# A change to a kernel

A Trainium2 kernel in raw Bass. Each change is traced through the code before it is run; then its result is given, and at the end why.

## The inputs

From the reference program:

~~~python
D_MODEL = 1024
BATCH = 1
SEQ = 256
DEPTH = 1
CHUNK = 64
D_POOL = D_MODEL // 2
POOL_WINDOWS = (2, 4, 8, 16)
POOL_GROUPS = len(POOL_WINDOWS)
POOL_GROUP_DIM = D_POOL // POOL_GROUPS
D_CONV = D_MODEL // 2
CONV_WIDTH = 3
D_IN = D_POOL + 3 * D_CONV + 2 * D_MODEL
N_KEYS = 128
N_EXPERTS = N_KEYS * N_KEYS
PEER_HEADS = 8
PEER_QUERY_DIM = 256
PEER_HALF = PEER_QUERY_DIM // 2
PEER_TOPK = 16
PEER_TOKEN_BLOCK = 128
RMS_EPS = 1e-6
A_HEADS = 8
A_HEAD_DIM = 128
IDX_HEADS = 8
IDX_DIM = 64
TOPK_MAX = 256
Q_BLOCK = 128
REL_BUCKETS = 32
REL_MAX_DIST = 128
B_HEADS = 8
B_HEAD_DIM = D_MODEL // B_HEADS
B_CHUNK = 64
C_HEADS = 4
C_QK_DIM = 256
C_V_DIM = 512
C_CHUNK = 128
N_GROUPS = 4
EXPERTS_PER_GROUP = 8
N_EXPERTS_2 = N_GROUPS * EXPERTS_PER_GROUP
EXPERT_TOPK = 2
D_EXPERT = 512
EPS = 1e-6
A_WIDTH = A_HEADS * A_HEAD_DIM
B_WIDTH = B_HEADS * B_HEAD_DIM
C_QK_WIDTH = C_HEADS * C_QK_DIM
C_V_WIDTH = C_HEADS * C_V_DIM
N_IN = sum(IN_SPLITS)
_drawn_inputs = setup_inputs
def setup_inputs(seed=0):
    out = dict(first_inputs(seed))
    for name, value in second_inputs(seed + 1).items():
        if name != "x":
            out[name + "_2"] = value
    return out
def setup_inputs(seed=0):
    import zlib
    import numpy as np
    out = dict(_drawn_inputs(seed))
    spreads = {}
    factors = {'pool_scale': 2.871,
     'rel_bias_2': 2.79,
     'norm2_g_2': 3.129,
     'hgrn_norm_g_2': 8.0,
     'router_group_b_2': 8.0,
     'router_expert_b_2': 8.0}
    for name, (base, spread) in spreads.items():
        noise = np.random.default_rng([zlib.crc32(name.encode()), seed]).standard_normal(out[name].shape)
        drawn = base * np.exp(spread * noise) if base else spread * noise
        out[name] = jnp.asarray(drawn.astype(out[name].dtype))
    for name, factor in factors.items():
        out[name] = (out[name] * factor).astype(out[name].dtype)
    return out
~~~

## The kernel

This version passes the check below. Parts that the changes do not touch are left out, as marked.

~~~python
from contextlib import ExitStack
import numpy as np
import concourse.bass as bass
from concourse import mybir
F32 = mybir.dt.float32
F32R = mybir.dt.float32r
U32 = mybir.dt.uint32
I32 = mybir.dt.int32
ALU = mybir.AluOpType
ACT = mybir.ActivationFunctionType
AX = mybir.AxisListType
# ... lines 12 to 18 stand in the diff
ATT_SCALE = float(128) ** -0.5
C_ID, C_IOTA = 0, 128
# ... lines 21 to 23 left out
class Queue:
# ... lines 25 to 27 left out
    def wait(self, *tokens):
        for t in tokens:
# ... lines 30 to 35 left out
            if self.met.get(sem.name, 0) < value:
                self.met[sem.name] = value
                self.ops.append(lambda e, s=sem, v=value: e.wait_ge(s, v))
    def last(self):
        return (self.sem, self.count) if self.count else None
    def do(self, fn, *tokens):
        if self.linked:
            self.wait(self.last())
        self.wait(*tokens)
        self.count += 1
        self.ops.append(lambda e: fn(e).then_inc(self.sem, 1))
        return (self.sem, self.count)
    def plain(self, fn, *tokens):
        self.wait(*tokens)
        self.ops.append(fn)
    def dma(self, group, fn, *tokens):
        self.wait(*tokens)
        group.count += 16
        self.ops.append(lambda e: fn(e).then_inc(group.sem, 16))
        return (group.sem, group.count)
# ... lines 56 to 58 left out
class Chunk:
    def __init__(self, n, src, cols, sems):
        self.n, self.src, self.cols, self.slot = n, src, cols, n % RING
        self.tok = (sems[n % RING], 16 * (n // RING + 1))
        self.done = None
class Bank:
    def __init__(self, ap):
        self.ap, self.free = ap, None
class Part:
    def __init__(self, chunk, view, last, eng):
        self.chunk, self.view, self.last, self.eng = chunk, view, last, eng
class Splitter:
    def __init__(self, T, A, chunk, bufs):
        self.T, self.A, self.chunk, self.bufs = T, A, chunk, bufs
        self.free = [None] * len(bufs)
        self.parts, self.taken, self.made = [], 0, 0
    def expect(self, src, engines, cut):
        c = self.chunk(src)
        c.done = []
        for q in range(4):
            if cut == "cols":
                v = c.ap.rearrange("p (k n) -> p k n", k=8)[:, :, q * 128:q * 128 + 128]
            else:
                v = c.ap[:, q * 1024:q * 1024 + 1024]
            self.parts.append(Part(c, v, q == 3, engines[q % len(engines)]))
# ... lines 84 to 97 left out
        p.tok = p.eng.do(lambda e: e.tensor_tensor(lo, p.view, hi.bitcast(F32), ALU.subtract), a, p.chunk.tok,
                         self.free[i])
        p.chunk.done = [a, p.tok] + p.chunk.done[:3]
    def give(self, p, token):
        self.free[self.parts.index(p) % PARTS] = token
def free_dims(ap, *dims):
    return bass.AP(tensor=ap.tensor, offset=ap.offset, ap=[list(ap.ap[0])] + [list(d) for d in dims])
def build(nc, a, out):
    ctx = ExitStack()
    with ctx:
        def sb(name, n, dt=F32):
            return ctx.enter_context(nc.sbuf_tensor(name, [P, n], dt))
        def sem(name):
# ... lines 111 to 117 stand in the diff
        mod_d = nc.dram_tensor("mod_scratch", [6, 1024], F32, kind="Internal").ap()
        rr_d = nc.dram_tensor("rr_scratch", [8, 512], F32, kind="Internal").ap()
        ring_sems = [sem(f"s_ring{i}") for i in range(RING)]
        V = Queue(sem("s_dve"), True)
        A = Queue(sem("s_act"), True)
        G = Queue(sem("s_pool"), True)
        T = Queue(sem("s_pe"), False)
        def group(name):
            return Group(sem("d_" + name))
        chunks = []
        def chunk(src, cols=4096):
            c = Chunk(len(chunks), src, cols, ring_sems)
            chunks.append(c)
            c.ap = ring[c.slot][:, 0:cols]
            return c
        usable = list(range(8))
        turn = [0]
        def bank():
            b = banks[usable[turn[0] % len(usable)]]
            turn[0] += 1
            return b
        scopes = [ExitStack()]
        names = [0]
        def ar(n, dt=F32):
            names[0] += 1
            return scopes[-1].enter_context(nc.sbuf_tensor(f"t{names[0]}", [P, n], dt))[:, :]
        def inner():
            scopes.append(ExitStack())
# ... lines 146 to 154 left out
        def r3(ap, n):
            return ap.rearrange("p (a b) -> p a b", a=n)
        def mm(o, l, r, start, stop):
            return lambda e: e.matmul(o, l, r, start=start, stop=stop)
        x = r3(x_t[:, :], 2)
        ident = cid[:, C_ID:C_ID + 128]
        iota = cid[:, C_IOTA:C_IOTA + 16]
        g_c = group("const")
# ... lines 163 to 168 stand in the diff
        cvw = ar(12)
        A.dma(g_c, lambda e: e.dma_start(pgw, a["pgw"]))
        A.dma(g_c, lambda e: e.dma_start(invc, a["cst"][:, C_INV:C_INV + 1024]))
        A.dma(g_c, lambda e: e.dma_start(pcs, a["pcs"]))
        A.dma(g_c, lambda e: e.dma_start(cvw, a["cvw"]))
        def row_load(q, grp, i, src, *toks):
# ... lines 175 to 192 stand in the diff
            V.do(lambda e: e.reciprocal(r, sq), *toks)
# ... lines 194 to 236 left out
        def proj_t(sp, rhs, evac, *toks):
            xh, xl = rhs
            for half in range(2):
                b = bank()
                for j in range(2):
                    p = sp.take()
                    o = b.ap[:, j * 256:j * 256 + 256]
                    for k in range(8):
                        T.plain(mm(o, p.lo[:, k, :], xh[:, k, :], k == 0, False), p.tok, b.free, *toks)
                    for k in range(8):
                        T.plain(mm(o, p.hi[:, k, :], xl[:, k, :], False, False))
                    for k in range(8):
                        f = mm(o, p.hi[:, k, :], xh[:, k, :], False, k == 7)
                        if k == 7:
                            t = T.do(f)
                        else:
                            T.plain(f)
                    sp.give(p, t)
                    if j == 1:
                        b.free = evac(half, b.ap, t)
                    yield
        def proj_n(sp, lhs, evac, *toks):
            xh, xl = lhs
            bs = [bank(), bank()]
            for q in range(4):
# ... lines 262 to 274 left out
                sp.give(p, ts[1])
                if q == 3:
# ... lines 277 to 285 stand in the diff
                b = bank()
                for k in range(nk):
                    f = mm(b.ap, lhs[:, k, tt * 128:tt * 128 + 128], w[:, k, :], k == 0, k == nk - 1)
                    if k == nk - 1:
                        t = T.do(f)
                    else:
                        T.plain(f, c.tok, b.free, *toks)
                b.free = evac(tt, b.ap, t)
            c.done = t
        hT = (r3(ar(2048, F32R), 8), r3(ar(2048, F32R), 8))
        hN_f = ar(2048)
        hN = r3(hN_f, 2)
# ... lines 298 to 300 left out
        zb, zv, aT, bT = (r3(ar(1024), 4) for _ in range(4))
        pf, cy = r3(pf_f, 4), zv
# ... lines 303 to 327 stand in the diff
            V.do(lambda e, lv=lv, d=d, lo=lo: e.tensor_tensor(
                pp[lv + 1][:, :, lo:272], pp[lv][:, lv > 0:, lo:272], pp[lv][:, lv > 0:, lo - d:272 - d], ALU.add),
# ... lines 330 to 357 left out
        sg = r3(hN_f, 8)
# ... lines 359 to 362 left out
                    def evac(half, ps, t, n=n):
                        k = A.do(lambda e: e.activation(dst[:, 4 * n + 2 * half:4 * n + 2 * half + 2, :], r3(ps, 2),
                                                        ACT.Sigmoid), t, free)
                        got.append(k)
                        return k
                    yield from proj_t(sp, hT, evac, *toks)
            return got, make()
        def branch(c, tmp, kts, blks, sgs, tsg, m0, first, *toks):
# ... lines 371 to 382 left out
            else:
                b.free = V.do(lambda e: e.tensor_tensor(tmp, sgs, r3(b.ap[:, :], 2), ALU.mult), t, tsg)
                k = V.do(lambda e: e.tensor_tensor(m_, m_, tmp, ALU.add))
            return t, k
# ... lines 387 to 393 stand in the diff
                                lambda blk, w=w, rhs=rhs: [(w[:, k, blk * 128:blk * 128 + 128], rhs[:, k, :])
# ... lines 395 to 400 stand in the diff
                return V.do(lambda e: e.tensor_tensor(x[:, tt, n * 512:n * 512 + 512],
                                                      x[:, tt, n * 512:n * 512 + 512], ps, ALU.add), t)
# ... lines 403 to 416 stand in the diff
        topf = ar(512).rearrange("p (t h k) -> p t h k", t=2, h=16)
        cand = ar(2048)
        oh = cand
        junk = cand[:, 0:1024]
        fs = ar(256)
        fp = ar(256).bitcast(U32)
        fa = ar(256).bitcast(U32)
# ... lines 424 to 433 stand in the diff
        hT = (r3(ar(2048, F32R), 8), r3(ar(2048, F32R), 8))
        sp = Splitter(T, A, chunk, split_bufs())
        for n in range(4):
            sp.expect(a["w_q"][n], [G, V], "cols")
# ... lines 438 to 450 stand in the diff
                k = copy_out(half, qT[:, 4 * n + 2 * half:4 * n + 2 * half + 2, :], r3(ps, 2), t)
                t_q.append(k)
                return k
# ... lines 454 to 457 left out
        for tt in range(2):
            for q in range(4):
                b = bank()
                for j in range(4):
# ... lines 462 to 465 left out
                    else:
                        T.plain(f, c.tok, b.free, t_q)
                t_s[tt, q] = b.free = A.do(lambda e, tt=tt, q=q, b=b: e.activation(
# ... lines 469 to 475 stand in the diff
        tops_f, topi_f, topf_f = flat(tops), flat(topi), flat(topf)
        t_idx = {}
        def picks(tt):
# ... lines 479 to 522 left out
            def expo():
                k = A.do(lambda e: e.activation(wts[:, fr], wts[:, fr], ACT.Exp), V.last())
                V.do(lambda e: e.tensor_reduce(sm[:, s0:s0 + 8], w3, AX.X, ALU.add), k)
            steps.append(expo)
# ... lines 527 to 551 stand in the diff
            s = ng[0] % NGB
# ... lines 553 to 557 left out
        def dots(c0):
            for col in range(c0, c0 + 2):
                gather(col)
                s, t = got[col]
                V.do(lambda e, s=s, col=col, hN=hN: e.tensor_tensor_reduce(
                    out=gb[s][:, 0:1024], in0=gb[s][:, 0:1024], in1=hN[:, col // 128, :], scale=1.0, scalar=0.0,
# ... lines 564 to 574 stand in the diff
                 got["act", c0])
            for col in range(c0, c0 + 2):
                s = got[col][0]
# ... lines 578 to 603 stand in the diff
        def run_t(dst, n, toks_out, fn=ACT.Copy):
            def evac(half, ps, t):
                d = dst[:, 4 * n + 2 * half:4 * n + 2 * half + 2, :]
                k = A.do(lambda e: e.activation(d, r3(ps, 2), fn), t)
                toks_out.append(k)
                return k
            return proj_t(sp, hT, evac, ht)
        def run_n(dst, n, toks_out):
            def evac(tt, ps, t):
                d = dst[:, tt, n * 512:n * 512 + 512]
                k = A.do(lambda e: e.activation(d, ps, ACT.Copy), t)
                toks_out.append(k)
                return k
            return proj_n(sp, hT, evac, ht)
        def run_silu(dst, toks_out, free, fix=None):
            def evac(tt, ps, t):
                d = dst[tt]
                k = A.do(lambda e: e.activation(d, ps, ACT.Sigmoid), t, free)
                k = V.do(lambda e: e.tensor_tensor(d, d, ps, ALU.mult), k)
                k2 = V.do(lambda e: e.tensor_tensor(r3(d, 4), r3(d, 4), fix, ALU.mult)) if fix is not None else k
                toks_out.append(k2)
                return k
# ... lines 626 to 637 left out
        GV, GG = [G, V], [G]
        wa, wb, wc = a["w_branch_a_2"], a["w_branch_b_2"], a["w_branch_c_2"]
        raw = wire([("t", w2[4], GV)] + [("t", w2[n], GG) for n in range(4)] + [("n", w2[5], GG), ("n", w2[6], GG)]
                   + [("t", w2[27], GG), ("t", w2[28], GV)] + [("raw", wa[n], "a") for n in range(2)]
                   + [("t", w2[n], GV) for n in (9, 10, 7, 8)] + [("n", w2[n], GV) for n in (11, 12)]
                   + [("n", w2[n], GG) for n in (13, 14)] + [("t", w2[n], GG) for n in (29, 30)]
                   + [("raw", wb[n], "b") for n in range(2)]
                   + [("t", w2[n], GV) for n in range(15, 19)]
# ... lines 646 to 648 left out
        def merge(cks, oT, nk, first, toks, t_sg):
            for n in range(2):
# ... lines 651 to 658 left out
                for c in cs_:
                    c.done = t
# ... lines 661 to 666 stand in the diff
        ikE, ikO = ar(256), ar(256)
# ... lines 668 to 684 left out
        ht = transposes_split(r3(hold, 2), hT[0], hT[1], 8, t_hold)
# ... lines 686 to 689 left out
        b.free = A.do(lambda e, b=b: e.activation(rrs[0:8, :], b.ap[0:8, :], ACT.Copy), t)
# ... lines 691 to 696 left out
        for tt in range(2):
            n = 128 * (tt + 1)
            for h in range(8):
                t_rev = A.dma(g_rev, lambda e, tt=tt, n=n, h=h: e.dma_start(
# ... lines 701 to 706 stand in the diff
        for k in range(8):
# ... lines 708 to 715 left out
        A.do(lambda e, b=b: e.activation(ikE[0:64, :], b.ap[0:64, 0:256], ACT.Copy), t, z1)
        b.free = t_ik = A.do(lambda e, b=b: e.activation(ikO[64:128, :], b.ap[64:128, 0:256], ACT.Copy), t, z2)
        b = bank()
        for tt in range(2):
# ... lines 720 to 729 left out
        b.free = t_iw = V.do(lambda e, b=b: e.tensor_scalar(iw, r3(b.ap[:, 0:16], 2), IDX_SCALE, None, ALU.mult), t)
        for tt in range(2):
# ... lines 732 to 765 left out
        for tt in range(2):
# ... lines 767 to 777 left out
        for tt in range(2):
# ... lines 779 to 802 left out
        for tt in range(2):
# ... lines 804 to 814 left out
        for tt in range(2):
# ... lines 816 to 842 left out
        t_m = merge(raw["a"], oaT, 8, True, t_oa, t_sg)
        toks = barrier()
# ... lines 845 to 851 left out
        masks = ar(8 * 128).bitcast(I32)
# ... lines 853 to 859 stand in the diff
        t_gb = A.dma(g_b, lambda e: e.dma_start(hg, a["hgrn_norm_g_2"][0, :].partition_broadcast(P)))
# ... lines 861 to 863 left out
        G.do(lambda e, E=E: e.memset(E, 1.0))
# ... lines 865 to 875 left out
        V.do(lambda e, bk=bk: e.tensor_tensor(b3(bk), b3(bk), om_b, ALU.mult), t_bf)
        V.do(lambda e, bk=bk: e.tensor_tensor(b3(bk), b3(bk), lb_b, ALU.add))
        t_f = V.do(lambda e, bl=bl, bk=bk: e.tensor_scalar(bl, bk, 2.0 ** -63, None, ALU.max))
        V.do(lambda e, bk=bk: e.tensor_scalar(bk, bk, -1.0, 1.0, ALU.mult, ALU.add))
# ... lines 880 to 947 left out
        V.do(lambda e, E=E, Gt=Gt, bk=bk: e.tensor_tensor(hv(Gt, 0), hv(E, 0), hv(bk, 0), ALU.mult), k, t_mm)
# ... lines 949 to 966 left out
        for tt in range(2):
# ... lines 968 to 982 left out
        V.do(lambda e, sqj=sqj, bq=bq: e.tensor_tensor(sqj, bq, bq, ALU.mult), t_on)
        h_ss, h_ms, h_sq, h_r, h_t = (sst[:, 16 * i:16 * i + 16] for i in range(5))
        V.do(lambda e, sqj=sqj: e.tensor_reduce(h_ss, r3(sqj, 16), AX.X, ALU.add))
        t_e = V.do(lambda e: e.tensor_scalar(h_ms, h_ss, 1.0 / 128, 1e-6, ALU.mult, ALU.add))
        for _ in filler:
# ... lines 988 to 990 left out
        V.do(lambda e, bq=bq: e.tensor_tensor(r3(bq, 16), r3(bq, 16), free_dims(h_r, [1, 16], [0, 128]), ALU.mult))
# ... lines 992 to 994 left out
        t_m = merge(raw["b"], obT, 8, False, t_ob, t_sg)
        toks = barrier()
# ... lines 997 to 1000 left out
        rt1, rt2 = ar(1024), ar(1024)
# ... lines 1002 to 1015 left out
        for src in (cq, ck_):
# ... lines 1017 to 1031 left out
        turned = None
# ... lines 1033 to 1058 left out
        for h in range(4):
# ... lines 1060 to 1083 left out
            t_oc += transposes(oc[i], ocT[:, 4 * h:4 * h + 4, :], 4, k)
            oc_free[i] = T.last()
# ... lines 1086 to 1105 stand in the diff
        lg = ar(72)
        sc4 = ar(96)
        s8 = ar(200)
# ... lines 1109 to 1112 left out
        sel = ar(1024)
        selT = ar(1024)
        xg = (r3(ar(4096, F32R), 8), r3(ar(4096, F32R), 8))
        gsel = ar(32)
        sgb = [ar(512) for _ in range(2)]
        hge = [ar(512) for _ in range(2)]
        hgT = [(r3(ar(512, F32R), 4), r3(ar(512, F32R), 4)) for _ in range(2)]
        bufs = split_bufs()
# ... lines 1121 to 1134 stand in the diff
            for k in range(8):
# ... lines 1136 to 1141 left out
        b.free = V.do(lambda e, b=b: e.tensor_tensor(lg3, r3(b.ap[:, 0:72], 2), free_dims(rbb, [0, 2], [1, 36]), ALU.add), t, t_go)
        gl = lg3[:, :, 0:4]
        vv = lambda o, n: free_dims(sc4[:, o:o + 1], [n, 2], [1, n])
        vb = lambda o, n: free_dims(sc4[:, o:o + 1], [1, 2], [0, n])
        gsum, gp = sc4[:, 2:4], sc4[:, 4:6]
        eqg, ohg = vv(8, 4), vv(16, 4)
        def first_one(dst, src, mx_o, n, tmp_o):
            V.do(lambda e: e.tensor_reduce(sc4[:, mx_o:mx_o + 2], src, AX.X, ALU.max))
            V.do(lambda e: e.tensor_tensor(dst, src, vb(mx_o, n), ALU.is_equal))
            rank = free_dims(iota[:, 0:1], [0, 2], [1, n])
            V.do(lambda e: e.scalar_tensor_tensor(out=dst, in0=rank, scalar=-16.0, in1=dst, op0=ALU.add, op1=ALU.mult))
            V.do(lambda e: e.tensor_reduce(sc4[:, tmp_o:tmp_o + 2], dst, AX.X, ALU.min))
            return V.do(lambda e: e.tensor_tensor(dst, dst, vb(tmp_o, n), ALU.is_equal))
# ... lines 1155 to 1162 left out
        V.do(lambda e, b=b: e.tensor_scalar(pos[:, 0:8], b.ap[:, 0:8], 1.0, None, ALU.add), t)
        V.do(lambda e: e.tensor_tensor(pos[:, 0:8], pos[:, 0:8], sc4[:, 16:24], ALU.mult))
# ... lines 1165 to 1196 stand in the diff
                    t_sel = V.do(lambda e, g=g, tt=tt: e.tensor_scalar(
# ... lines 1198 to 1202 left out
            for k in range(8):
# ... lines 1204 to 1206 left out
                q = A.do(lambda e, k=k, b=b: e.activation(xg[0][:, k, :], b.ap, ACT.Copy), t)
# ... lines 1208 to 1245 stand in the diff
                        for kk in range(2):
                            k, w = 2 * q + kk, slice(kk * 512, kk * 512 + 512)
                            T.plain(mm(b.ap, xg[0][:, k, rows], p.hi[:, w], k == 0, False), p.tok, b.free, t_xg)
                            T.plain(mm(b.ap, xg[1][:, k, rows], p.hi[:, w], False, False))
                            f = mm(b.ap, xg[0][:, k, rows], p.lo[:, w], False, k == 7)
                            if kk:
                                t = T.do(f)
                            else:
                                T.plain(f)
                        sp.give(p, t)
                    got.append((b, t))
                (bg_, tg), (bu_, tu) = got
# ... lines 1258 to 1266 stand in the diff
                                                         hge[ex % 2][:, j * 128:j * 128 + 128], ident))
                    if j == 3:
                        done["t", ex] = T.do(f)
                    else:
# ... lines 1271 to 1278 stand in the diff
                        yb = y[g % 2][n]
# ... lines 1280 to 1295 left out
            def back(g):
                for tt in range(2):
                    for n in range(2):
# ... lines 1299 to 1318 stand in the diff
            T2, V2, A2 = (Queue(sem(f"s_{n}{p}"), n != "pe") for n in ("pe", "dve", "act"))
            for q in (T2, V2, A2):
                q.wait(*marks)
            sems2 = [sem(f"s_ring{i}_{p}") for i in range(RING)]
            more = []
            def chunk2(src, more=more, sems2=sems2):
                c = Chunk(len(more), src, 4096, sems2)
# ... lines 1326 to 1334 left out
            for q in (T2, V2, A2):
                q.wait(T2.last(), V2.last(), A2.last())
            rest.append((p, T2, V2, A2, more, marks))
# ... lines 1338 to 1344 stand in the diff
        block = ctx.enter_context(nc.Block())
        def run(e, ops):
            for f in ops:
                if isinstance(f, tuple):
                    p, inner = f
# ... lines 1350 to 1354 left out
        def load(e, cs, before):
            for c in cs:
# ... lines 1357 to 1363 left out
                e.dma_start(ring[c.slot][:, 0:c.cols], c.src).then_inc(c.tok[0], 16)
# ... lines 1365 to 1399 left out
    rel = np.maximum(255 - np.arange(512), 0)
# ... lines 1401 to 1419 left out
    def cols(w, cw=512):
# ... lines 1421 to 1427 left out
    aq, ak, av, iq, ik, iw, bq, bf, bi, bg, cq, ck, cv, cg, ga, gb, gc = (
        w2[:, offs[n]:offs[n + 1]] for n in range(17))
# ... lines 1430 to 1467 left out
~~~

## The check

Each version is built for the chip and then run in the instruction-level simulator with its race detector on. The run must end, and the outputs must be finite and agree with the reference within bounds. A version can fail by a data race, a semaphore race, a deadlock, NaN or inf, wrong values, a read of memory that it has not written, or a refusal by the build. The simulator fills memory that was never written with NaN and refuses most reads of bytes that still belong to an earlier tile.

## Change 1, to the kernel above

~~~diff
--- before.py
+++ after.py
@@ -12,7 +12,7 @@
 P = 128
 RING = 3
 PARTS = 4
-NGB = 6
+NGB = 9
 CAP = 128
 BIG = 3.0e38
 IDX_SCALE = float(512) ** -0.5
@@ -111,7 +111,7 @@
             return ctx.enter_context(nc.semaphore(name))
         ring = [sb(f"ring{i}", 4096) for i in range(RING)]
         x_t = sb("x", 2048)
-        grow = [sb(f"g{i}", 1024) for i in range(3)]
+        grow = [sb(f"g{i}", 1024) for i in range(4)]
         cid = sb("cid", 144)
         st = sb("st", 64)
         banks = [Bank(ctx.enter_context(nc.psum_tensor(f"ps{i}", [P, 512], F32))[:, :]) for i in range(8)]
@@ -163,6 +163,8 @@
         A.dma(g_c, lambda e: e.dma_start(x, a["x"].rearrange("b (t p) d -> p (b t) d", p=P)))
         A.dma(g_c, lambda e: e.dma_start(cid[:, :], a["cst"][:, 0:144]))
         inner()
+        hold = ar(2048)
+        inner()
         pgw = ar(512)
         invc = ar(1024)
         pcs = ar(4)
@@ -175,18 +177,23 @@
             return q.dma(grp, lambda e: e.dma_start(grow[i][:, :], src.partition_broadcast(P)), *toks)
         row_load(A, g_c, 0, a["g_mix"][0, :])
         row_load(A, g_c, 1, a["g_ffn"][0, :])
-        c_tok = row_load(A, g_c, 2, a["g_final"])
-        def rmsnorm(src, g, dst, junk, cols, *toks):
-            ss, ms, sq, r, t = (st[:, 2 * i:2 * i + 2] for i in range(5))
-            for tt in range(2):
+        cs, csg, one = ar(8), ar(8), ar(1)
+        adab = ar(512)
+        row_load(A, g_c, 2, a["g_final"])
+        A.dma(g_c, lambda e: e.dma_start(cs, a["c_2"]))
+        c_tok = A.dma(g_c, lambda e: e.dma_start(adab[0:12, :], a["ada_b_2"].rearrange("o (n c) -> (o n) c", n=12)))
+        def rmsnorm(src, g, dst, junk, cols, *toks, tiles=(0, 1)):
+            first, end = tiles[0], tiles[-1] + 1
+            ss, (ms, sq, r, t) = st[:, 0:2], (st[:, 2 * i + first:2 * i + end] for i in range(1, 5))
+            for tt in tiles:
                 s = A.do(lambda e, tt=tt: e.activation(junk, src[:, tt, :], ACT.Square,
                                                        accum_out=ss[:, tt:tt + 1]), *toks)
-            m = V.do(lambda e: e.tensor_scalar(ms, ss, 1.0 / cols, 1e-6, ALU.mult, ALU.add), s)
+            m = V.do(lambda e: e.tensor_scalar(ms, ss[:, first:end], 1.0 / cols, 1e-6, ALU.mult, ALU.add), s)
             s = A.do(lambda e: e.activation(sq, ms, ACT.Sqrt), m)
             inv_sqrt(r, sq, ms, t, s)
-            for tt in range(2):
+            for tt in tiles:
                 k = V.do(lambda e, tt=tt: e.scalar_tensor_tensor(
-                    out=dst[:, tt, :], in0=src[:, tt, :], scalar=r[:, tt:tt + 1], in1=g,
+                    out=dst[:, tt, :], in0=src[:, tt, :], scalar=st[:, 6 + tt:7 + tt], in1=g,
                     op0=ALU.mult, op1=ALU.mult), *toks)
             return k
         def inv_sqrt(r, sq, ms, t, *toks):
@@ -277,9 +284,9 @@
                     for tt in range(2):
                         bs[tt].free = evac(tt, bs[tt].ap, ts[tt])
                 yield
-        def go(gen):
+        def go(gen, beside=lambda: None):
             for _ in gen:
-                pass
+                beside()
         def proj_n32(c, lhs, nk, evac, *toks):
             w = r3(c.ap, nk)
             for tt in range(2):
@@ -303,25 +310,74 @@
         mT = r3(ar(2048), 8)
         tmp = r3(ar(512), 2)
         sp = Splitter(T, A, chunk, split_bufs())
-        for n in range(4):
+        msum = [ar(512) for _ in range(2)]
+        modr = [ar(512) for _ in range(2)]
+        c_ada = []
+        def ada_chunk():
+            c_ada.append(chunk(a["ada_w_2"][len(c_ada)]))
+        for n in range(6):
             sp.expect(a["w_in"][n], [G, V], "cols")
-        sp.expect(a["w_in"][4], [G, V], "cols")
-        sp.expect(a["w_in"][5], [G, V], "cols")
+            ada_chunk()
         c_wbp = chunk(a["wbp"])
-        sp.expect(a["w_in"][6], [G, V], "cols")
-        sp.expect(a["w_in"][7], [G, V], "cols")
+        for n in range(6, 8):
+            sp.expect(a["w_in"][n], [G, V], "cols")
+            ada_chunk()
         c_wbc = chunk(a["wbc"])
-        c_wo = [chunk(a["w_out"][n]) for n in range(2)]
+        ada_chunk()
+        ada_chunk()
+        c_wo = []
+        for n in range(2):
+            c_wo.append(chunk(a["w_out"][n]))
+            ada_chunk()
+        t_ones = G.do(lambda e: e.memset(one, 1.0))
         z1 = G.do(lambda e: e.memset(pp[0][:, :, 0:16], 0.0))
         z2 = G.do(lambda e: e.memset(cu[:, :, 0:2], 0.0))
         ht = transposes_split(hN, hT[0], hT[1], 8, rmsnorm(x, grow[0][:, :], hN, pf_f, 1024, c_tok))
+        k = A.do(lambda e: e.activation(csg, cs, ACT.Sigmoid), c_tok)
+        t_cs = V.do(lambda e: e.tensor_tensor(csg, csg, cs, ALU.mult), k)
+        g_md = [group(f"mod{i}") for i in range(2)]
+        t_om = [None, None]
+        def modulation():
+            t_am = [None, None]
+            ended = []
+            def summed(n, i):
+                b = bank()
+                T.plain(mm(b.ap[0:1, :], one, msum[i], True, False), c_ada[n].done, b.free, t_ones)
+                t_am[i] = T.do(mm(b.ap[0:1, :], ident[0:12, n:n + 1], adab[0:12, :], False, True))
+                return b
+            def stored(n, i, b):
+                b.free = A.do(lambda e: e.activation(modr[i][0:1, :], b.ap[0:1, :], ACT.Copy), t_am[i], t_om[i])
+                t_om[i] = A.dma(g_md[i], lambda e: e.dma_start(
+                    mod_d[n // 2:n // 2 + 1, n % 2 * 512:n % 2 * 512 + 512], modr[i][0:1, :]), b.free)
+            for n, c in enumerate(c_ada):
+                i, w = n % 2, r3(c.ap, 8)
+                V.do(lambda e, i=i, w=w: e.tensor_scalar(msum[i], w[:, 0, :], csg[:, 0:1], None, ALU.mult),
+                     c.tok, t_cs, t_am[i])
+                yield
+                for k in range(1, 8):
+                    c.done = V.do(lambda e, i=i, w=w, k=k: e.scalar_tensor_tensor(
+                        out=msum[i], in0=w[:, k, :], scalar=csg[:, k:k + 1], in1=msum[i], op0=ALU.mult, op1=ALU.add))
+                    if n and k == 3:
+                        ended.append(summed(n - 1, 1 - i))
+                    if n and k == 6:
+                        stored(n - 1, 1 - i, ended.pop())
+                    yield
+            yield
+            yield
+            b = summed(11, 1)
+            yield
+            stored(11, 1, b)
+        ada = modulation()
+        def pour(n=2):
+            for _ in range(n):
+                next(ada, None)
         pre = {}
         for name, dst, off in (("p", pp[0], 16), ("c", cu, 2), ("b", zb, 0), ("v", zv, 0)):
             def evac(half, ps, t, dst=dst, off=off, name=name):
                 k = copy_out(1, dst[:, 2 * half:2 * half + 2, off:off + 256], r3(ps, 2), t)
                 pre.setdefault(name, []).append(k)
                 return k
-            go(proj_t(sp, hT, evac, ht))
+            go(proj_t(sp, hT, evac, ht), pour)
         for lv in range(4):
             d = 1 << lv
             lo = 2 * d - 1
@@ -387,7 +443,7 @@
         t_m = None
         for br, (c, rhs, toks) in enumerate(((c_wbp, aT, t_a), (c_wbc, bT, t_b))):
             t_sg, make = gates(sp, sg, t_m)
-            go(make)
+            go(make, pour)
             w = r3(c.ap, 4)
             for q in range(4):
                 t, t_m = branch(c.tok, tmp,
@@ -395,6 +451,8 @@
                                                            for k in range(4)],
                                 (2 * q, 2 * q + 1), sg[:, 2 * q:2 * q + 2, :], t_sg[q],
                                 2 * q, br == 0, toks)
+                if br:
+                    pour(4)
             c.done = t
         def add_x(tt, n):
             def f(ps, t):
@@ -403,14 +461,18 @@
             return f
         for n in range(2):
             proj_n32(c_wo[n], mT, 8, lambda tt, ps, t, n=n: add_x(tt, n)(ps, t), t_m)
+            pour(8)
+        pour(100)
+        t_md = list(t_om)
         barrier()
         leave()
         inner()
-        hN = r3(ar(2048), 2)
+        hN = r3(hold, 2)
         idx_u = ar(256).bitcast(U32)
         wts = ar(256)
         act = ar(256)
-        S = ar(2 * 16 * 128).rearrange("p (t h k) -> p t h k", t=2, h=16)
+        S_f = ar(2 * 16 * 128)
+        S = S_f.rearrange("p (t h k) -> p t h k", t=2, h=16)
         S2 = ar(256)
         tops = ar(512).rearrange("p (t h k) -> p t h k", t=2, h=16)
         topi = ar(512).bitcast(U32).rearrange("p (t h k) -> p t h k", t=2, h=16)
@@ -424,10 +486,6 @@
         faf = ar(256)
         ab = [ar(256) for _ in range(2)]
         sm = ar(64)
-        cs = ar(8)
-        csg = ar(8)
-        adab = [ar(512) for _ in range(2)]
-        modr = [ar(512) for _ in range(2)]
         qT_f = ar(4096)
         qT = r3(qT_f, 16)
         inner()
@@ -438,13 +496,6 @@
         gbs = [group(f"gb{i}") for i in range(NGB)]
         t_h2 = rmsnorm(x, grow[1][:, :], hN, junk, 1024)
         ht = transposes_split(hN, hT[0], hT[1], 8, t_h2)
-        g_m = group("mod")
-        g_ab = [group(f"adab{i}") for i in range(2)]
-        g_md = [group(f"mod{i}") for i in range(2)]
-        t_cm = A.dma(g_m, lambda e: e.dma_start(cs, a["c_2"]))
-        z = [G.do(lambda e, i=i: e.memset(adab[i], 0.0)) for i in range(2)]
-        k = A.do(lambda e: e.activation(csg, cs, ACT.Sigmoid), t_cm)
-        t_cs = V.do(lambda e: e.tensor_tensor(csg, csg, cs, ALU.mult), k)
         t_q = []
         for n in range(4):
             def evac(half, ps, t, n=n):
@@ -469,7 +520,7 @@
                     S[:, tt, 4 * q:4 * q + 4, :], r3(b.ap[:, :], 4), ACT.Copy), t)
         c.done = t_qT = t
         leave()
-        gb = [qT_f[:, 0:2048], qT_f[:, 2048:4096]] + [ar(2048) for _ in range(NGB - 2)]
+        gb = [qT_f[:, 0:2048], qT_f[:, 2048:4096], S_f[:, 0:2048]] + [ar(2048) for _ in range(NGB - 3)]
         def bc(ap2, off, *dims):
             return free_dims(ap2[:, off:off + 1], *dims)
         flat = lambda ap: ap.rearrange("p t h k -> p (t h k)")
@@ -527,25 +578,24 @@
             v(lambda e: e.reciprocal(sm[:, s0 + 8:s0 + 16], sm[:, s0:s0 + 8]))
             v(lambda e: e.tensor_tensor(w3, w3, free_dims(sm[:, s0 + 8:s0 + 9], [1, 8], [0, 16]), ALU.mult))
             return steps
-        t_am = [None, None]
-        t_om = [None, None]
-        for n in range(12):
-            i = n % 2
-            t_ab = A.dma(g_ab[i], lambda e, n=n, i=i: e.dma_start(adab[i][0:1, :], a["ada_b_2"][:, n * 512:n * 512 + 512]),
-                         t_am[i], z[i])
-            c = chunk(a["ada_w_2"][n])
-            w = r3(c.ap, 8)
-            b = bank()
-            for k in range(8):
-                T.plain(mm(b.ap[0:1, :], csg[:, k:k + 1], w[:, k, :], k == 0, False), c.tok, b.free, t_cs)
-            t_am[i] = c.done = t = T.do(mm(b.ap[0:1, :], ident[:, 0:1], adab[i], False, True), t_ab)
-            b.free = A.do(lambda e, i=i, b=b: e.activation(modr[i][0:1, :], b.ap[0:1, :], ACT.Copy), t, t_om[i])
-            t_om[i] = A.dma(g_md[i], lambda e, n=n, i=i: e.dma_start(
-                mod_d[n // 2:n // 2 + 1, n % 2 * 512:n % 2 * 512 + 512], modr[i][0:1, :]), b.free)
-        t_md = list(t_om)
         for step in picks(0):
             step()
-        gfree = [t_qT] * NGB
+        t_S0 = V.last()
+        g_r = [group(f"row{i}") for i in range(4)]
+        k0 = row_load(A, g_r[0], 0, a["norm1_g_2"][0, :], t_h2)
+        k1 = row_load(A, g_r[1], 1, mod_d[1, :], t_h2, t_md)
+        t_sh = row_load(A, g_r[3], 3, mod_d[0, :], t_md)
+        def scale_rows(s_row, g_row, *toks):
+            return V.do(lambda e: e.scalar_tensor_tensor(
+                out=grow[s_row][:, :], in0=grow[s_row][:, :], scalar=1.0, in1=grow[g_row][:, :],
+                op0=ALU.add, op1=ALU.mult), *toks)
+        scale_rows(1, 0, k0, k1)
+        def finish(tt):
+            rmsnorm(x, grow[2][:, :], x, junk, 1024, V.last(), tiles=(tt,))
+            rmsnorm(x, grow[1][:, :], hN, junk, 1024, V.last(), tiles=(tt,))
+            rows = hN[:, tt, :]
+            return V.do(lambda e: e.tensor_tensor(rows, rows, grow[3][:, :], ALU.add), t_sh)
+        gfree = [t_qT, t_qT, t_S0] + [t_qT] * (NGB - 3)
         ng = [0]
         got = {}
         def gather(col):
@@ -564,11 +614,11 @@
                     op0=ALU.mult, op1=ALU.add, accum_out=act[:, col:col + 1]), t)
             got["act", c0] = A.do(lambda e: e.activation(act[:, c0:c0 + 2], act[:, c0:c0 + 2], ACT.Gelu), V.last())
         later = picks(1)
+        n_later = len(later)
         dots(0)
         for c0 in range(0, 256, 2):
-            for _ in range(3):
-                if later:
-                    later.pop(0)()
+            while later and len(later) > n_later - n_later * (c0 + 2) // 120:
+                later.pop(0)()
             if c0 + 2 < 256:
                 dots(c0 + 2)
             V.do(lambda e, c0=c0: e.tensor_tensor(wts[:, c0:c0 + 2], wts[:, c0:c0 + 2], act[:, c0:c0 + 2], ALU.mult),
@@ -578,26 +628,16 @@
                 gfree[s] = V.do(lambda e, s=s, col=col: e.scalar_tensor_tensor(
                     out=x[:, col // 128, :], in0=gb[s][:, 1024:2048], scalar=wts[:, col:col + 1],
                     in1=x[:, col // 128, :], op0=ALU.mult, op1=ALU.add))
-        t_x = rmsnorm(x, grow[2][:, :], x, junk, 1024, V.last())
-        g_r = [group(f"row{i}") for i in range(3)]
-        def modulated(norm, sc_row, sh_row, dst, junk, *toks):
-            k0 = row_load(A, g_r[0], 0, norm, V.last())
-            k1 = row_load(A, g_r[1], 1, mod_d[sc_row, :], V.last(), t_md)
-            k2 = row_load(A, g_r[2], 2, mod_d[sh_row, :], V.last(), t_md)
-            V.do(lambda e: e.scalar_tensor_tensor(out=grow[1][:, :], in0=grow[1][:, :], scalar=1.0,
-                                                  in1=grow[0][:, :], op0=ALU.add, op1=ALU.mult), k0, k1)
-            rmsnorm(x, grow[1][:, :], dst, junk, 1024, *toks)
-            for tt in range(2):
-                k = V.do(lambda e, tt=tt: e.tensor_tensor(dst[:, tt, :], dst[:, tt, :], grow[2][:, :], ALU.add), k2)
-            return k
+            if c0 == 126:
+                finish(0)
+        t_hold = finish(1)
         w2 = a["w_in_2"]
         barrier()
         leave()
         inner()
         hT = (r3(ar(2048, F32R), 8), r3(ar(2048, F32R), 8))
-        mT_f, hold = ar(2048), ar(2048)
-        mT, sg = r3(mT_f, 8), r3(hold, 8)
-        t_hold = modulated(a["norm1_g_2"][0, :], 1, 0, r3(hold, 2), mT_f[:, 0:1024], t_x)
+        mT = r3(ar(2048), 8)
+        sg = r3(hold, 8)
         rel = ar(512)
         tmp = r3(rel, 2)
         sp = Splitter(T, A, chunk, split_bufs())
@@ -661,6 +701,10 @@
             return k
         inner()
         toks = [T.last(), A.last(), V.last(), G.last()]
+        t_gt1 = row_load(A, g_r[0], 0, mod_d[2, :], toks)
+        k1 = row_load(A, g_r[1], 1, mod_d[4, :], toks)
+        t_sh = row_load(A, g_r[2], 2, mod_d[3, :], toks)
+        k3 = row_load(A, g_r[3], 3, a["norm2_g_2"][0, :], toks)
         aq_f, ak_f = ar(2048), ar(2048)
         aq, ak = r3(aq_f, 8), r3(ak_f, 8)
         iq = r3(ar(1024), 4)
@@ -701,6 +745,8 @@
                     bias[tt][:, h, :], bass.AP(tensor=rr_d.tensor, offset=h * 512 + 128 - tt * 128,
                                                ap=[[1, 128], [1, n]])), t_rr)
         t_aq, t_av, t_iq, t_oa = [], [], [], []
+        t_rows = scale_rows(1, 3, k1, k3)
+        t_gf = row_load(A, g_r[3], 3, a["final_norm_g_2"], t_rows)
         go(run_t(iq, 0, t_iq))
         w3h, w3l = r3(wsh, 8), r3(wsl, 8)
         b = bank()
@@ -853,7 +899,7 @@
         lbt = ar(40)
         hg = ar(128)
         bls = ar(8)
-        sst = ar(96)
+        sst = ar(80)
         g_b = group("hgrn")
         A.dma(g_b, lambda e: e.dma_start(masks, a["masks"]), toks)
         A.dma(g_b, lambda e: e.dma_start(lbt[:, 0:8], a["hgrn_lb_raw_2"]))
@@ -1086,20 +1132,29 @@
         t_sg, make_c = gates(sp, sg, t_m, ht)
         go(make_c)
         t_m = merge(raw["c"], ocT, 16, False, t_oc, t_sg)
-        k0 = row_load(A, g_r[0], 0, mod_d[2, :], V.last())
-        for n in range(2):
-            def evac(tt, ps, t, n=n):
-                k = V.do(lambda e: e.tensor_tensor(rel, ps, grow[0][:, n * 512:n * 512 + 512], ALU.mult), t, k0)
-                V.do(lambda e: e.tensor_tensor(x[:, tt, n * 512:n * 512 + 512], x[:, tt, n * 512:n * 512 + 512],
-                                               rel, ALU.add))
-                return k
-            proj_n32(raw["o"][n], mT, 8, evac, t_m)
+        hN = r3(hold, 2)
+        for tt in range(2):
+            for n in range(2):
+                b = bank()
+                c, w = raw["o"][n], r3(raw["o"][n].ap, 8)
+                for k in range(8):
+                    f = mm(b.ap, mT[:, k, tt * 128:tt * 128 + 128], w[:, k, :], k == 0, k == 7)
+                    if k == 7:
+                        c.done = t = T.do(f)
+                    else:
+                        T.plain(f, c.tok, b.free, t_m)
+                xs = x[:, tt, n * 512:n * 512 + 512]
+                b.free = V.do(lambda e, b=b, n=n: e.tensor_tensor(
+                    rel, b.ap, grow[0][:, n * 512:n * 512 + 512], ALU.mult), t, t_gt1)
+                V.do(lambda e, xs=xs: e.tensor_tensor(xs, xs, rel, ALU.add))
+            rmsnorm(x, grow[1][:, :], hN, rt1, 1024, V.last(), tiles=(tt,))
+            t_hn = V.do(lambda e, tt=tt: e.tensor_tensor(hN[:, tt, :], hN[:, tt, :], grow[2][:, :], ALU.add), t_sh)
+        t_g2 = row_load(A, g_r[0], 0, mod_d[5, :], V.last())
         leave()
         toks = barrier()
         leave()
         inner()
         hT = r3(ar(2048), 8)
-        hN = r3(ar(2048), 2)
         junk = ar(1024)
         rw = ar(8 * 36)
         rbb = ar(36)
@@ -1121,14 +1176,12 @@
         yg = [ar(1024) for _ in range(2)]
         ytmp = ar(512)
         ctx.callback(leave)
+        ctx.callback(leave)
         g_o = group("moe")
         A.dma(g_o, lambda e: e.dma_start(rw, a["rw"]), toks)
         A.dma(g_o, lambda e: e.dma_start(cm, a["cst"][:, C_MOE:C_MOE + 384]))
         t_go = A.dma(g_o, lambda e: e.dma_start(rbb, a["rb"][0, :].partition_broadcast(P)))
-        t_hn = modulated(a["norm2_g_2"][0, :], 4, 3, hN, junk)
         ht = transposes(hN, hT, 8, t_hn)
-        t_g2 = row_load(A, g_r[0], 0, mod_d[5, :], V.last())
-        t_gf = row_load(A, g_r[1], 1, a["final_norm_g_2"], V.last())
         b = bank()
         rw3 = r3(rw, 8)
         for tt in range(2):
@@ -1165,32 +1218,34 @@
         V.do(lambda e: e.tensor_scalar(pos[:, 0:8], pos[:, 0:8], -1.0, None, ALU.add))
         b.free = V.do(lambda e, b=b: e.tensor_reduce(cnt[:, 0:1], b.ap[:, 8:12], AX.X, ALU.max))
         t_many = V.do(lambda e: e.tensor_copy(many, cnt[:, 0:1]))
-        V.do(lambda e: e.tensor_tensor(eqg, gl, vb(0, 4), ALU.subtract))
-        k = A.do(lambda e: e.activation(sc4[:, 8:16], sc4[:, 8:16], ACT.Exp), V.last())
-        V.do(lambda e: e.tensor_reduce(gsum, eqg, AX.X, ALU.add), k)
-        V.do(lambda e: e.reciprocal(gp, gsum))
-        el = free_dims(lg[:, 4:5], [36, 2], [1, 8], [8, 4])
-        prod = s8[:, 0:64]
-        V.do(lambda e: e.tensor_tensor(free_dims(prod, [32, 2], [4, 8], [1, 4]), el,
-                                       free_dims(sc4[:, 16:17], [4, 2], [0, 8], [1, 4]), ALU.mult))
-        ing = r3(s8[:, 64:80], 2)
-        V.do(lambda e: e.tensor_reduce(s8[:, 64:80], free_dims(prod, [4, 16], [1, 4]), AX.X, ALU.add))
-        oh1, oh2, in2 = r3(s8[:, 80:96], 2), r3(s8[:, 96:112], 2), r3(s8[:, 112:128], 2)
-        first_one(oh1, ing, 26, 8, 28)
-        V.do(lambda e: e.scalar_tensor_tensor(out=in2, in0=oh1, scalar=-BIG, in1=ing, op0=ALU.mult, op1=ALU.add))
-        first_one(oh2, in2, 30, 8, 32)
-        gex, den, w1 = sc4[:, 34:36], sc4[:, 36:38], sc4[:, 38:40]
-        k = V.do(lambda e: e.tensor_tensor(gex, sc4[:, 30:32], sc4[:, 26:28], ALU.subtract))
-        k = A.do(lambda e: e.activation(gex, gex, ACT.Exp), k)
-        V.do(lambda e: e.tensor_scalar(den, gex, 1.0, None, ALU.add), k)
-        V.do(lambda e: e.reciprocal(w1, den))
-        V.do(lambda e: e.tensor_tensor(w1, w1, gp, ALU.mult))
-        V.do(lambda e: e.tensor_tensor(gex, gex, w1, ALU.mult))
-        V.do(lambda e: e.tensor_tensor(oh1, oh1, vb(38, 8), ALU.mult))
-        V.do(lambda e: e.tensor_tensor(oh2, oh2, vb(34, 8), ALU.mult))
-        t_gate = V.do(lambda e: e.tensor_tensor(oh1, oh1, oh2, ALU.add))
+        def gating():
+            V.do(lambda e: e.tensor_tensor(eqg, gl, vb(0, 4), ALU.subtract))
+            k = A.do(lambda e: e.activation(sc4[:, 8:16], sc4[:, 8:16], ACT.Exp), V.last())
+            V.do(lambda e: e.tensor_reduce(gsum, eqg, AX.X, ALU.add), k)
+            V.do(lambda e: e.reciprocal(gp, gsum))
+            el = free_dims(lg[:, 4:5], [36, 2], [1, 8], [8, 4])
+            prod = s8[:, 0:64]
+            V.do(lambda e: e.tensor_tensor(free_dims(prod, [32, 2], [4, 8], [1, 4]), el,
+                                           free_dims(sc4[:, 16:17], [4, 2], [0, 8], [1, 4]), ALU.mult))
+            ing = r3(s8[:, 64:80], 2)
+            V.do(lambda e: e.tensor_reduce(s8[:, 64:80], free_dims(prod, [4, 16], [1, 4]), AX.X, ALU.add))
+            oh1, oh2, in2 = r3(s8[:, 80:96], 2), r3(s8[:, 96:112], 2), r3(s8[:, 112:128], 2)
+            first_one(oh1, ing, 26, 8, 28)
+            V.do(lambda e: e.scalar_tensor_tensor(out=in2, in0=oh1, scalar=-BIG, in1=ing, op0=ALU.mult, op1=ALU.add))
+            first_one(oh2, in2, 30, 8, 32)
+            gex, den, w1 = sc4[:, 34:36], sc4[:, 36:38], sc4[:, 38:40]
+            k = V.do(lambda e: e.tensor_tensor(gex, sc4[:, 30:32], sc4[:, 26:28], ALU.subtract))
+            k = A.do(lambda e: e.activation(gex, gex, ACT.Exp), k)
+            V.do(lambda e: e.tensor_scalar(den, gex, 1.0, None, ALU.add), k)
+            V.do(lambda e: e.reciprocal(w1, den))
+            V.do(lambda e: e.tensor_tensor(w1, w1, gp, ALU.mult))
+            V.do(lambda e: e.tensor_tensor(gex, gex, w1, ALU.mult))
+            V.do(lambda e: e.tensor_tensor(oh1, oh1, vb(38, 8), ALU.mult))
+            V.do(lambda e: e.tensor_tensor(oh2, oh2, vb(34, 8), ALU.mult))
+            return V.do(lambda e: e.tensor_tensor(oh1, oh1, oh2, ALU.add))
         y = [[banks[4], banks[5]], [banks[6], banks[7]]]
         usable[:] = [0, 1, 2, 3]
+        t_gate = []
         def experts(T, V, A, chunk, first, engines):
             for g in range(4):
                 for tt in range(2):
@@ -1208,38 +1263,43 @@
                 b.free = V.do(lambda e, k=k, b=b: e.tensor_tensor(xg[1][:, k, :], b.ap, xg[0][:, k, :].bitcast(F32),
                                                                   ALU.subtract), q)
                 t_xg.append(b.free)
-            b = bank()
-            for g in range(4):
-                for tt in range(2):
-                    f = mm(b.ap[:, g * 8:g * 8 + 8], sel[:, tt * 512 + g * 128:tt * 512 + g * 128 + 128],
-                           s8[:, 80 + 8 * tt:88 + 8 * tt], tt == 0, tt == 1)
-                    if g == 3 and tt:
-                        t = T.do(f)
-                    else:
-                        T.plain(f, b.free, t_gate)
-            b.free = t_gs = V.do(lambda e, b=b: e.tensor_copy(gsel, b.ap[:, 0:32]), t)
-            for q in range(2):
-                b = bank()
-                for j in range(4):
-                    g, tt = 2 * q + j // 2, j % 2
-                    f = (lambda e, b=b, j=j, g=g, tt=tt: e.transpose(
-                        b.ap[:, j * 128:j * 128 + 128], sel[:, tt * 512 + g * 128:tt * 512 + g * 128 + 128], ident))
-                    if j == 3:
-                        t = T.do(f)
-                    else:
-                        T.plain(f, b.free)
-                b.free = t_st = V.do(lambda e, q=q, b=b: e.tensor_copy(selT[:, q * 512:q * 512 + 512], b.ap[:, :]), t)
             done = {}
             sp = Splitter(T, A, chunk, bufs)
             for src, ex in ([("eg", 0), ("eu", 0)] + [(src, ex + (src != "ed")) for ex in range(32)
                                                       for src in ("eg", "eu", "ed") if ex + (src != "ed") < 32]):
                 sp.expect(a[src][ex], engines, "rows")
-            def up(ex):
+            def places():
+                if not t_gate:
+                    t_gate.append(gating())
+                b = bank()
+                for g in range(4):
+                    for tt in range(2):
+                        f = mm(b.ap[:, g * 8:g * 8 + 8], sel[:, tt * 512 + g * 128:tt * 512 + g * 128 + 128],
+                               s8[:, 80 + 8 * tt:88 + 8 * tt], tt == 0, tt == 1)
+                        if g == 3 and tt:
+                            t = T.do(f)
+                        else:
+                            T.plain(f, b.free, t_gate)
+                b.free = done["gs"] = V.do(lambda e, b=b: e.tensor_copy(gsel, b.ap[:, 0:32]), t)
+                for q in range(2):
+                    b = bank()
+                    for j in range(4):
+                        g, tt = 2 * q + j // 2, j % 2
+                        f = (lambda e, b=b, j=j, g=g, tt=tt: e.transpose(
+                            b.ap[:, j * 128:j * 128 + 128], sel[:, tt * 512 + g * 128:tt * 512 + g * 128 + 128], ident))
+                        if j == 3:
+                            t = T.do(f)
+                        else:
+                            T.plain(f, b.free)
+                    b.free = done["st"] = V.do(lambda e, q=q, b=b: e.tensor_copy(selT[:, q * 512:q * 512 + 512], b.ap[:, :]), t)
+            def up(ex, between):
                 g = ex // 8
                 hb, sb_ = hge[ex % 2], sgb[ex % 2]
                 got = []
                 rows = slice(g * 128, g * 128 + 128)
-                for _ in range(2):
+                for part in range(2):
+                    if part:
+                        between()
                     b = bank()
                     for q in range(4):
                         p = sp.take()
@@ -1258,9 +1318,8 @@
                 bg_.free = k = A.do(lambda e: e.activation(sb_, bg_.ap[:, :], ACT.Silu), tg, done.get(("h", ex - 2)))
                 bu_.free = done["h", ex] = V.do(lambda e: e.scalar_tensor_tensor(
                     out=hb, in0=sb_, scalar=gsel[:, ex:ex + 1], in1=bu_.ap[:, :], op0=ALU.mult, op1=ALU.mult),
-                    k, tu, t_gs, done.get(("t", ex - 2)))
-            def down(ex):
-                g = ex // 8
+                    k, tu, done["gs"], done.get(("t", ex - 2)))
+            def turned(ex):
                 b = bank()
                 for j in range(4):
                     f = (lambda e, b=b, j=j: e.transpose(b.ap[:, j * 128:j * 128 + 128],
@@ -1271,8 +1330,12 @@
                         T.plain(f, b.free, done["h", ex])
                 hh, hl = hgT[ex % 2]
                 k = A.do(lambda e, b=b: e.activation(hh, r3(b.ap, 4), ACT.Copy), done["t", ex], done.get(("d", ex - 2)))
-                b.free = t_h = V.do(lambda e, b=b: e.tensor_tensor(hl, r3(b.ap, 4), hh.bitcast(F32), ALU.subtract),
-                                    k, done.get(("d", ex - 2)))
+                b.free = done["hT", ex] = V.do(lambda e, b=b: e.tensor_tensor(
+                    hl, r3(b.ap, 4), hh.bitcast(F32), ALU.subtract), k, done.get(("d", ex - 2)))
+            def down(ex):
+                g = ex // 8
+                hh, hl = hgT[ex % 2]
+                t_h = done["hT", ex]
                 for k in range(4):
                     p = sp.take()
                     for n in range(2):
@@ -1299,20 +1362,22 @@
                         b = bank()
                         done["s", g] = t = T.do(mm(
                             b.ap[:, :], selT[:, g * 256 + tt * 128:g * 256 + tt * 128 + 128],
-                            yg[g % 2][:, n * 512:n * 512 + 512], True, True), b.free, done["y", g], t_st)
+                            yg[g % 2][:, n * 512:n * 512 + 512], True, True), b.free, done["y", g], done["st"])
                         xs = x[:, tt, n * 512:n * 512 + 512]
                         b.free = V.do(lambda e, b=b, n=n: e.tensor_tensor(
                             ytmp, b.ap[:, :], grow[0][:, n * 512:n * 512 + 512], ALU.mult), t, t_g2)
                         V.do(lambda e, xs=xs: e.tensor_tensor(xs, xs, ytmp, ALU.add))
-            up(0)
+            up(0, places)
             for ex in range(32):
                 if ex < 31:
-                    up(ex + 1)
+                    up(ex + 1, lambda: turned(ex))
+                else:
+                    turned(ex)
                 down(ex)
                 if ex % 8 == 1 and ex > 8:
                     back(ex // 8 - 1)
             back(3)
-        experts(T, V, A, chunk, 0, [G, V, V])
+        experts(T, V, A, chunk, 0, [V])
         rest = []
         for p in range(1, 256 // CAP):
             marks = [q.last() for q in (T, V, A, G)]
@@ -1338,7 +1403,7 @@
             for q, q2 in ((T, T2), (V, V2), (A, A2)):
                 q.ops.append((p, q2.ops))
         t_x = V.last()
-        t_f = rmsnorm(x, grow[1][:, :], hN, junk, 1024, t_x, t_gf)
+        t_f = rmsnorm(x, grow[3][:, :], hN, junk, 1024, t_x, t_gf)
         g_out = group("out")
         t_out = A.dma(g_out, lambda e: e.dma_start(out.rearrange("b (t p) d -> p (b t) d", p=P), hN), t_f)
         A.wait(t_out)
~~~

### Trace

1. The diff in order.
   - `NGB` 6→9; a fourth `grow`; `hold` moves to an outer scope.
   - `cs`, `csg`, `one`, `adab` and two loads on `g_c`; `rmsnorm` gains `tiles`; `go` gains `beside`.
   - First mixer: `msum`, `modr`, `modulation()` on V/T/A interleaved by `pour`, with `ada_w_2` chunks woven into the ring.
   - PEER phase: `hN` in `hold`, `S_f[:, 0:2048]` as a gather buffer, the old ada loop removed, rows loaded early, `finish(0)` after c0=126, `finish(1)` at the end.
   - Second block: four early row loads, `scale_rows(1, 3)`, `sst` 96→80, output projection ordered by `tt`.
   - MoE: `gating()` and `places()` deferred, `up(ex, between)`, `turned(ex)`, engines `[V]`, final norm from `grow[3]`.

2. Space in the PEER phase, in floats.
   - Base: ring 12288 + x 2048 + grow 4096 + cid 144 + st 64 + hold 2048 = 20688.
   - Phase: idx_u, wts, act 768; S 4096; S2 256; tops, topi, topf 1536; cand 2048; fs, fp, fa 768; faf 256; ab 512; sm 64; qT 4096, giving 14400.
   - Six gather buffers add 12288.
   - The total of 47376 floats is 189504 bytes, and the Trainium skill's SBUF page gives about 208 KiB usable. It fits with more than 20 KiB to spare.
   - MoE: 20688 plus about 28900 visible is about 50000 of about 53200. It grows by 1024 net, and the small tiles in left-out lines have 3000 floats of room.
   - The HGRN scope total cannot be formed. Its visible `sst` slices end at 16·5 = 80, which matches `ar(80)`.

3. Can the woven ring deadlock?
   - Chunk numbers: w0=0, a0=1, w1=2, …, a5=11, wbp=12, w6=13, a6=14, w7=15, a7=16, wbc=17, a8=18, a9=19, wo0=20, a10=21, wo1=22, a11=23.
   - `proj_t` yields four times and `pour` takes two steps each, so 8 steps per weight chunk. One ada chunk uses exactly 8 steps.
   - First trip: w0 is used beside a0. Chunk 4 needs a0, whose V operations are already queued.
   - Middle: gates br 0 takes chunks 8 and 10 beside 9 and 11. Split lookahead into 13 needs 10, not 11.
   - During br 1, `pour(4)` four times is 16 steps, chunks 18 and 19, which need 15 and 16. wo0=20 needs 17, done after the loop.
   - Last: a11=23 needs 20, already done. No cycle appears.

4. `summed` takes a bank at step 4 of a chunk, and `stored` sets its `free` at step 7. Can `bank()` come round to it in between?
   - With eight usable banks, at most one `branch` call or one half of a projection lies between, a few banks at most. The long stretches between pours begin at multiples of 8 steps, where nothing is pending.
   - `msum[i]` rewrites wait `t_am[i]`, and `modr[i]` rewrites wait `t_om[i]`. `one` is covered by `t_ones`, and `adab` by `c_tok`, which reaches T through `t_cs` and V. These close.

5. The matmul `ident[0:12, n:n+1]` against `adab[0:12, :]` has K=12 and picks bias row n. It adds with start False onto the column sum started by `one`. All 12 rows are written by the DMA. Legal and defined.

6. PEER: `finish(0)` rewrites `hN` tile 0 after c0=126.
   - `dots(128)` is already queued but reads tile 1, and the dots for columns below 128 precede it on V. `junk` aliases `cand`; all `later` steps are popped by c0=118, where (c0+2)/120 is 1, and A waits `V.last()`.
   - `S_f` tile 0 is handed over after `t_S0`, taken after `picks(0)`. `grow[1]` is reloaded after `t_h2`. `mod_d` reads wait `t_md`.
   - With `tiles=(1,)`, `r` is `st[:, 7:8]`, matching `st[:, 6 + tt:7 + tt]`.

7. Second block rows: the loads into `grow[0..3]` wait `toks`, which includes `V.last()` after `finish(1)`. `t_gf` waits `t_rows`. The evacuation multiply waits `t_gt1`, the add of `grow[2]` waits `t_sh`, and `t_g2` waits `V.last()`. No hole is visible.

8. MoE banks: `usable[:] = [0, 1, 2, 3]`, and `bank()` returns `banks[usable[turn[0] % len(usable)]]` without checking that the previous user has set `free`. How many banks are taken inside `up(0, places)`?
   - Part 0: one `b = bank()`, say bank r. Its group ends with token tg and `got.append((b, t))`. `b.free` still holds the old xg evacuation token.
   - `between()` is `places()`: one bank for the `gsel` product (r+1), then `for q in range(2): b = bank()` (r+2, r+3).
   - Part 1: `b = bank()` gives r+4, which is r modulo 4. It is the same Bank object as part 0.

9. Is part 1 held back until the Silu has read bank r?
   - Its first matmul waits `p.tok, b.free, t_xg`. `b.free` is replaced only later, at `bg_.free = k = A.do(... ACT.Silu ..., tg, ...)`, after both parts have been emitted. So nothing waits for the Silu.
   - T therefore starts a new group in bank r with k == 0, replacing expert 0's gate product with its up product.

10. Does another chain order the Silu behind all of part 1?
   - It waits tg, a count reached before `places`. On the A queue it also follows the hi-half splits of parts 4 to 7 and whatever lookahead `take` queued. `take` itself is left out.
   - A split into a reused buffer can wait only for a token already given. While part 7 is being taken, `give` has reached part 6. The last quarter's matmuls, on part 7, have no completion wait in front of the Silu.
   - A's read of bank r and T's writes for q=3 are unordered. The Trainium skill's PSUM page says a TensorE write and a ScalarE read on one bank and quadrant together collide. The V read waits tu and is ordered, but reads the same bank.

11. The other trips: `up(ex + 1, lambda: turned(ex))` takes one bank, one in `turned`, then one, so r, r+1, r+2 differ. `down` uses y in banks 4 to 7. `back` runs with nothing pending. Only `up(0, places)` takes five from four, and it does so in the first pass, which always runs.

12. `experts(..., [V])` puts all lo-halves on V. Each waits A and already given T tokens, so no cycle shows. `gating()` runs once on the outer V and A, before `t_gate` is read.

13. Weighing: ring, rows and scopes close as far as printed. The bank wrap in `up(0, places)` is certain on every schedule. The last quarter's matmuls of part 1 and the Silu of part 0 share a bank with no order between them. Expert 0's values would also be wrong, but the unordered access should be reported first, as a data race.

Verdict before the run: it fails with a data race (chance of passing: 4 in 100).

### Result

The version failed with a data race.

~~~text
PsumBankConflict: PSUM bank conflict (core 0): Activation READ(ps3) and the earlier PE WRITE(ps3) both use PSUM bank 3, partitions 0-31, and nothing orders them: the earlier instruction is PE instruction #4652 and engine Activation is only synchronized with PE instructions through #4646.
Prior Instruction I-6530 :  PE Matmult out=[dt.float32@ps3_set:[[512, 128], [1, 512]]] in=[dt.float32r@t163_set+512:[[1024, 128], [1, 512]], dt.float32r@t145_set+3584:[[4096, 128], [1, 128]]] start_tensor_calc=False stop_tensor_calc=True tile_size=(128, 128) tile_position=(0, 0)  update:S[s_pe]++1
Current Instruction I-21603 : ACT Activation wait:S[s_act]>=531 out=[dt.float32@t148_set:[[512, 128], [1, 512]]] in=[dt.float32@ps3_set:[[512, 128], [1, 512]], 0, 1, 0] func=ActivationFunctionType.Silu  update:S[s_act]++1
~~~

## Trying a fix

Steps 8 to 10 found this. Bank `ps3` is r: Activation's Silu reads it for part 0, while PE instruction #4652, the signalling last matmul of part 1, writes it and Activation is synchronized with PE only through #4646. A repair must keep five `bank()` calls from wrapping before `bg_.free` names the Silu. Moving both transpose groups behind `up(0, places)` does so.

~~~diff
--- before.py
+++ after.py
@@ -1282,4 +1282,5 @@
                             T.plain(f, b.free, t_gate)
                 b.free = done["gs"] = V.do(lambda e, b=b: e.tensor_copy(gsel, b.ap[:, 0:32]), t)
+            def turn_sel():
                 for q in range(2):
                     b = bank()
@@ -1369,4 +1370,5 @@
                         V.do(lambda e, xs=xs: e.tensor_tensor(xs, xs, ytmp, ALU.add))
             up(0, places)
+            turn_sel()
             for ex in range(32):
                 if ex < 31:
~~~

Now `up(0, places)` takes r, r+1 and r+2. The transposes follow in r+3 and again r, whose `free` is by then the Silu token, so the tensor queue waits for it. `done["gs"]` still precedes its use, and `done["st"]` is set before the first `back`. All new waits name tokens already queued, so no cycle appears; no space is added. The remaining risk is a second fault later in the expert passes that the conflict hid. Chance of passing: 85 in 100.

The patched version passed the check.

The run confirms that no bank conflict is left in what the check executed; the patched version was not run on a chip. The patch cures the fault: three banks are taken up to part 1, and the second transpose group waits for the Silu. It gives up the transposes' place between the parts, while `gating()` and the `gsel` product stay there. No other printed callback wraps the rotation.

## Why change 1 failed

The deciding rule comes from the code: a bank is protected only by the token in its `free`, and `bank()` hands out the next one in turn without looking for a reader still to be emitted. Before the change, both parts of `up` took adjacent banks with no `bank()` call between them.

On a chip the Silu would read up values, partial or complete: it is ordered after PE instruction #4646, and by then part 1 has already overwritten the gate product. The Trainium skill's PSUM page says that an overlapping TensorE write and ScalarE read raise an error and mostly return wrong data.

The trace in hindsight. The forecast before the run was right. Step 8 decided it by counting five banks from four; steps 9 and 10 found no wait for the Silu and left only the last quarter unordered. The message's gap agrees: 4652 - 4646 = 6, two `kk` with three products each. Those steps hold.

Step 10 inferred the split order with `take` left out. The MoE estimate in step 2, and step 11's reading that `down` takes no bank besides the printed `y` banks, also rest on left-out lines.

The patched version keeps the woven ring, the `modulation` banks, early `finish(0)`, the row loads and `[V]`, so the doubts of steps 2 to 7 and 12 are settled for this check. The wrong values for expert 0 that step 13 expected have the same cause; the patched version's outputs agree with the reference.

To carry over. When a callback that takes banks is placed between a bank's producer and the line that sets its `free`, count every `bank()` call in between against the number of usable banks. If the rotation wraps, the next producer in that bank must wait for the reader: the reader has to be emitted and its token stored before the bank is handed out again. Otherwise fewer banks must be taken in between, or more must be usable.
